# A change to a kernel

A Trainium2 kernel in raw Bass. Each change is traced through the code before it is run; then its result is given, and at the end why.

## The inputs

From the reference program:

~~~python
D_MODEL = 1024
BATCH = 1
SEQ = 256
DEPTH = 2
GRID_W = 64
CTX_LEN = 256
LN_EPS = 1e-5
D_CONV = 512
CONV_WIDTH = 31
N_Q_HEADS = 8
N_KV_HEADS = 2
HEAD_DIM = 64
WINDOW = 128
BLOCK = 128
ROPE_BASE = 10000.0
D_ATTN = N_Q_HEADS * HEAD_DIM
D_KV = N_KV_HEADS * HEAD_DIM
N_MLSTM_HEADS = 4
MLSTM_HEAD_DIM = 128
D_MLSTM = N_MLSTM_HEADS * MLSTM_HEAD_DIM
CHUNK = 64
N_GATE_COLS = 2 * 2 * N_MLSTM_HEADS
N_BRANCHES = 3
IN_SPLITS = (2 * D_CONV, D_ATTN, D_KV, D_KV, D_MLSTM, D_MLSTM, D_MLSTM, D_MLSTM, N_GATE_COLS, N_BRANCHES * D_MODEL)
D_IN = 2 * D_CONV + D_ATTN + 2 * D_KV + 4 * D_MLSTM + N_GATE_COLS + N_BRANCHES * D_MODEL
N_EXPERTS = 16
N_GROUPS = 4
EXPERTS_PER_GROUP = N_EXPERTS // N_GROUPS
TOP_K = 2
D_EXPERT = 512
kernel_name = "hybrid_conv_swa_mlstm_moe_dit"
_drawn_inputs = setup_inputs
def setup_inputs(seed: int = 0) -> dict:
    key = jax.random.key(seed)
    ks = iter(jax.random.split(key, 40))
    f32 = jnp.float32
    def nrm(shape, scale):
        return jax.random.normal(next(ks), shape, f32) * scale
    D = D_MODEL
    beta = (8.0 * DEPTH) ** -0.25
    f_bias = jnp.linspace(3.0, 6.0, N_MLSTM_HEADS, dtype=f32)
    ig_b = nrm((DEPTH, 2, N_MLSTM_HEADS), 0.1)
    fg_b = f_bias + nrm((DEPTH, 2, N_MLSTM_HEADS), 0.1)
    return {
        "x": nrm((BATCH, SEQ, D), 1.0),
        "c": nrm((BATCH, D), 1.0),
        "ctx": nrm((BATCH, CTX_LEN, D), 1.0),
        "c_ctx": nrm((D,), 1.0),
        "ln_in_g": 1.0 + nrm((D,), 0.02),
        "ln_in_b": nrm((D,), 0.02),
        "w_router": nrm((D, N_EXPERTS), D ** -0.5),
        "b_router": nrm((N_EXPERTS,), 0.01),
        "w_mod": nrm((DEPTH, D, 6 * D), D ** -0.5),
        "b_mod": nrm((DEPTH, 6 * D), 0.02),
        "w_in": nrm((DEPTH, D, D_IN), D ** -0.5),
        "conv_w": nrm((DEPTH, CONV_WIDTH, D_CONV), CONV_WIDTH ** -0.5),
        "conv_b": nrm((DEPTH, D_CONV), 0.02),
        "conv_ln_g": 1.0 + nrm((DEPTH, D_CONV), 0.02),
        "conv_ln_b": nrm((DEPTH, D_CONV), 0.02),
        "w_a_out": nrm((DEPTH, D_CONV, D), D_CONV ** -0.5),
        "attn_sink": nrm((DEPTH, N_Q_HEADS), 0.5),
        "w_b_out": nrm((DEPTH, D_ATTN, D), D_ATTN ** -0.5),
        "mlstm_gate_b": jnp.stack([ig_b, fg_b], axis=2),
        "mlstm_norm_g": 1.0 + nrm((DEPTH, D_MLSTM), 0.02),
        "w_c_out": nrm((DEPTH, D_MLSTM, D), D_MLSTM ** -0.5),
        "w_out": nrm((DEPTH, D, D), beta * D ** -0.5),
        "ln1_g": 1.0 + nrm((DEPTH, D), 0.02),
        "ln1_b": nrm((DEPTH, D), 0.02),
        "moe_w_gu": nrm((DEPTH, N_EXPERTS, D, 2 * D_EXPERT), D ** -0.5),
        "moe_w_dn": nrm((DEPTH, N_EXPERTS, D_EXPERT, D), beta * D_EXPERT ** -0.5),
        "ln2_g": 1.0 + nrm((DEPTH, D), 0.02),
        "ln2_b": nrm((DEPTH, D), 0.02),
    }
def setup_inputs(seed=0):
    import zlib
    import numpy as np
    out = dict(_drawn_inputs(seed))
    spreads = {}
    factors = {'conv_b': 6.042,
     'conv_ln_g': 7.382,
     'conv_ln_b': 8.0,
     'attn_sink': 22.82,
     'mlstm_norm_g': 7.351}
    for name, (base, spread) in spreads.items():
        noise = np.random.default_rng([zlib.crc32(name.encode()), seed]).standard_normal(out[name].shape)
        drawn = base * np.exp(spread * noise) if base else spread * noise
        out[name] = __import__('jax').numpy.asarray(drawn.astype(out[name].dtype))
    for name, factor in factors.items():
        out[name] = (out[name] * factor).astype(out[name].dtype)
    return out
~~~

## The kernel

This version passes the check below. Parts that the changes do not touch are left out, as marked.

~~~python
from contextlib import ExitStack
import numpy as np
import concourse.bass as bass
from concourse import mybir
F32 = mybir.dt.float32
ALU = mybir.AluOpType
ACT = mybir.ActivationFunctionType
AX_X = mybir.AxisListType.X
P = 128
D = 1024
KD = D // P
DEPTH = 2
S_LAT, S_CTX = 256, 256
T = S_LAT + S_CTX
TT = T // P
D_CONV, TAPS = 512, 31
PAD = TAPS // 2
CT = D_CONV // P
NQ, NKV, DH = 8, 2, 64
NH, MH = 4, 128
WINDOW, GRID_W, ROPE_BASE = 128, 64, 10000.0
NE, NG, EPG, DE, TOP_K = 16, 4, 4, 512, 2
# ... lines 23 to 34 left out
SH1, SC1, G1, SH2, SC2, G2 = 0, 8, 16, 24, 32, 40
N_MOD = 6 * KD
# ... lines 37 to 39 left out
def attention_units(layer):
    return [(qt, h) for qt in range(token_tiles(layer)) for h in range(NQ)]
# ... lines 42 to 47 stand in the diff
    return [(0, n) for n in range(MOD_FIRST, N_MOD // 2)] + [(1, n) for n in range(N_MOD // 2)]
def first_modulation():
    return [(0, n) for n in range(MOD_FIRST)]
def modulation_step(slots, s):
    before = slots[s - 1:s] if s else []
# ... lines 53 to 80 left out
def on_scalar(which, h, k, tiles):
    if tiles == 2:
# ... lines 83 to 90 stand in the diff
        later = later_modulation(l)
        order += [("tr1", l, h, k) for h in range(TT // 2) for k in range(KD // 2)]
        for j in range(CT):
            order += [("val", l, j), ("gate", l, j)]
        order += [("v", l), ("ig", l)]
        order += [("qk", l, t) for t in (4, 5, 0, 1, 2, 3)]
        order += [("perm", l, t) for t in range(6)]
# ... lines 98 to 105 stand in the diff
            order += [("PT", l, i - 2)] if 0 <= i - 2 < n else []
            order += [("PV", l, i - 3)] if 0 <= i - 3 < n else []
            order += modulation_step(later, i) if i < n else []
        order += [("yb_rows", l, t) for t in range(nt)]
        order += [("cols", l)]
# ... lines 111 to 158 left out
def build(nc, a, out):
    order, place = psum_order()
    with ExitStack() as ctx:
# ... lines 162 to 164 left out
        uT = sb("uT", [P, KD, T])
# ... lines 166 to 168 left out
        convT = sb("convT", [P, CT, T])
# ... lines 170 to 174 left out
        yab = sb("yab", [P, 8, T])
        wgate = sb("wgate", [P, KD, P])
        wrouter = sb("wrouter", [P, KD, 32])
        ident = sb("ident", [P, P])
        perm = sb("perm", [P, P])
        before = sb("before", [P, P])
# ... lines 181 to 184 left out
        ones_mean = sb("ones_mean", [P, P])
        smallT = sb("smallT", [P, DEPTH, N_MOD + 12])
        cT = sb("cT", [P, KD, 32])
        select = sb("select", [P, NE])
        lnT = sb("lnT", [P, 2 * DEPTH, 2, KD])
        fold = sb("fold", [P, 2 * DEPTH, 2, KD, 2])
        cwT = sb("cwT", [P, DEPTH, CT, TAPS])
# ... lines 192 to 202 left out
        mv = sb("mv", [P, TT, 2])
# ... lines 204 to 231 left out
        cw_rows = arena[0:TAPS, 0:DEPTH, :]
        small_rows = arena[0:N_MOD + 12, 2, 0:DEPTH * P].rearrange("r (l c) -> r l c", l=DEPTH)
        c_rows = arena[0:16, 3, 0:P]
        norm_rows = arena[0:32 * DEPTH, 4, 0:P]
        flat = arena[:, :, :].rearrange("p a b -> p (a b)")
        sq = flat[:, 0:CT * T].rearrange("p (a b) -> p a b", a=CT)
        grow = arena
# ... lines 239 to 264 left out
        def sem(name):
            return ctx.enter_context(nc.semaphore(name))
        ready = [sem(f"psum_ready{b}") for b in range(BANKS)]
# ... lines 268 to 274 stand in the diff
        first_scaled = sem("first_choice_scaled")
        x_loaded = [sem(f"x_loaded{h}") for h in range(2)]
        ln_loaded = sem("ln_rows_loaded")
        wgate_loaded = sem("wgate_loaded")
        wgate_cleared = sem("wgate_cleared")
        consts_set = sem("consts_set")
        c_ready = sem("c_ready")
        h_ready = sem("h_ready")
        ln_var, ln_std = sem("ln_var"), sem("ln_std")
        conv_ready, sq_ready, scaled_ready, ya_ready = (sem("conv_ready"), sem("conv_squares"), sem("conv_scaled"),
                                                        sem("ya_ready"))
        rope_ready = sem("rope_ready")
        yb_done = sem("attention_done")
        gate_x, gate_l, gate_m, gate_em = sem("gate_negabs"), sem("gate_softplus"), sem("gate_m"), sem("gate_exp_m")
        s_ready, p_exp, p_ready = sem("scores_ready"), sem("probs_exp"), sem("probs_ready")
        tri_ready = sem("tri_ready")
        hc_ready, hsq_ready, hvar, hstd, hn_ready = (sem("head_centered"), sem("head_squares"), sem("head_var"),
                                                     sem("head_std"), sem("head_normed"))
        merged_ready = sem("merged_ready")
        ROLE = {"x0": 0, "x1": 1, "g": 2, "h": 3, "u": 4, "d0": 5, "d1": 6}
        blk_ready = {r: sem(f"block_{r}_ready") for r in ROLE}
        blk_drained = {r: sem(f"block_{r}_drained") for r in ROLE}
        x_blk_loaded = [sem(f"block_tokens_loaded{u}") for u in range(2)]
        y_stored = [sem(f"block_output_stored{u}") for u in range(2)]
        picked, counted = sem("choices_ready"), sem("slots_ready")
        scattered = sem("tokens_scattered")
        gathered = [sem(f"outputs_gathered{t}") for t in range(TT)]
        zeros_set = sem("zeros_set")
        dve_chain, act_chain, out_sent = sem("dve_chain"), sem("act_chain"), sem("out_sent")
        def bank(*key):
            return psum[place[key][0]]
        def wait_ready(eng, *key):
            eng.wait_ge(ready[place[key][0]], place[key][1] + 1)
        def wait_bank(pe, *key):
            if place[key][1] > 0:
                pe.wait_ge(drained[place[key][0]], place[key][1])
        def wait_drained(eng, *key):
            eng.wait_ge(drained[place[key][0]], place[key][1] + 1)
        def ready_of(*key):
            return ready[place[key][0]]
        def drained_of(*key):
            return drained[place[key][0]]
        blk_base = [sum(n_blocks[:l]) for l in range(DEPTH)]
        xblk_base = [sum(n_blocks[:l]) + l for l in range(DEPTH)]
# ... lines 319 to 327 left out
        def slot8(s):
            return ring[:, s, :].rearrange("p (k n) -> p k n", k=KD)
# ... lines 330 to 332 left out
        for l in range(DEPTH):
# ... lines 334 to 361 left out
            nb = n_blocks[l]
# ... lines 363 to 370 left out
        def slot_of(*key):
            return index[key] % NS
        def wait_slot(eng, *key):
            eng.wait_ge(loaded[index[key] % NS], 32 * (index[key] // NS + 1))
        block = ctx.enter_context(nc.Block())
        @block.sync
        def _(sp):
            def load(key, offset=None):
                s = index[key] % NS
                w8, w4 = slot8(s), slot4(s)
                kind, l = key[0], key[1]
                if kind == "mod":
                    n = key[2]
                    src = wmod[l][:, :, bass.ds(n * 256, 256)]
# ... lines 385 to 412 left out
                else:
                    e, x = offset, key[3]
                    half = int(x[1])
                    if x[0] == "d":
                        src = a["moe_w_dn"][l, e].rearrange("(k p) n -> p k n", p=P)[:, :, half * 512:half * 512 + 512]
                    else:
                        c = "gu".index(x[0]) * DE
                        src = a["moe_w_gu"][l, e].rearrange("(k p) n -> p k n", p=P)[:, 4 * half:4 * half + 4, c:c + DE]
                    pairs = [(w4[:, 2 * g:2 * g + 2, :], src[:, 2 * g:2 * g + 2, :]) for g in range(2)]
                for dst, src in pairs:
                    sp.dma_start(dst, src).then_inc(loaded[s], 16)
            def load_when_free(key, offset=None):
                n = index[key]
                if n >= NS:
                    sp.wait_ge(stream[n - NS][1], stream[n - NS][2])
                load(key, offset)
# ... lines 429 to 434 left out
            while at < len(keys):
                key = keys[at]
                l = key[1]
                if key[0] == "moe":
                    nb = n_blocks[l]
# ... lines 440 to 449 stand in the diff
                    def weights_and_tokens(b, first, i):
                        e, e_before = expert(b), expert(b - 1)
                        for x in ("g0", "g1", "u0", "u1", "d0", "d1"):
                            k = ("moe", l, first, x)
# ... lines 454 to 456 left out
                        sp.wait_ge(blk_ready["x1"], b + (xblk_base[l] + 1))
# ... lines 458 to 467 left out
                else:
                    load_when_free(key)
                    at += 1
            sp.wait_ge(h_ready, sum(NORM_TILES))
            sp.dma_start(out.rearrange("b (t p) d -> p (b t) d", p=P), H[:, 0:2, :]).then_inc(out_sent, 16)
# ... lines 473 to 495 stand in the diff
            setup.append((block_row[:, :], a["k_blocks"]))
            setup.append((band[:, :, :], a["k_band"]))
            setup.append((tri[:, :, :], a["k_tri"]))
            setup.append((wrouter[:, :, 0:NE], a["w_router"].rearrange("(k p) n -> p k n", p=P)))
            setup.append((b_router[:, :], a["b_router"].partition_broadcast(P)))
            for l in range(DEPTH):
                setup.append((sink[:, l, :], a["attn_sink"][l].partition_broadcast(P)))
                setup.append((norm_g[:, l, :], a["mlstm_norm_g"][l].partition_broadcast(P)))
                for typ in range(2):
                    for d in range(2):
                        r = 64 * typ + 32 * d
# ... lines 507 to 513 stand in the diff
                pool.wait_ge(rows_used, w)
                for x, dst in (("g", ln_g), ("b", ln_b)):
                    pool.dma_start(dst, a[f"ln{2 - w % 2}_{x}"][(w - 1) // 2].partition_broadcast(P))\
                        .then_inc(ln_loaded, 16)
            def route_and_combine(l):
                nt, nb = token_tiles(l), n_blocks[l]
# ... lines 520 to 531 left out
                def store(b, u):
                    for r in ("d0", "d1"):
                        pool.wait_ge(blk_drained[r], b + (blk_base[l] + 1))
                    pool.dma_start(ys[bass.ds(b * CAP, CAP), :], y_blk[:, u, :]).then_inc(y_stored[u], 16)
                with pool.Fori(0, (nb - 1) // 2) as i:
# ... lines 537 to 546 stand in the diff
                for t in range(nt):
                    for c, dst in enumerate((y_first, y_second)):
# ... lines 549 to 554 stand in the diff
                pool.dma_start(H[:, 2 * tile:2 * tile + 2, :],
                               a[name].rearrange("b (t p) d -> p (b t) d", p=P)).then_inc(x_loaded[tile], 16)
# ... lines 557 to 559 left out
            for dst, src in setup:
                pool.dma_start(dst, src).then_inc(setup_loaded, 16)
            for l in range(DEPTH):
# ... lines 563 to 571 left out
                if l == 0:
# ... lines 573 to 575 left out
                    nb = n_blocks[0] + 2
# ... lines 577 to 586 left out
            pool.wait_ge(setup_loaded, SETUP)
# ... lines 588 to 590 left out
        def _(pe):
            def mm(dst, lhsT, rhs, start=True, stop=True):
# ... lines 593 to 613 stand in the diff
                def modulation(slots, s):
                    if 1 <= s <= len(slots):
# ... lines 616 to 622 left out
                    if s < len(slots):
# ... lines 624 to 626 left out
                        w = slot8(slot_of("mod", *x))
                        for k in range(KD):
                            q = 32 * (k % 4)
# ... lines 630 to 637 stand in the diff
                    pe.wait_ge(h_ready, 2 * (norm_halves(2 * l + which) + h + 1))
                    for k in range(KD // 2):
# ... lines 640 to 662 left out
                w = slot8(slot_of("v", l))
                wait_bank(pe, "v", l)
                for t in range(TT):
                    for k in range(KD):
# ... lines 667 to 672 stand in the diff
                pe.wait_ge(k_copy_loaded, 32 * (l + 1))
                for g in range(NKV):
                    by_channel(slot8(slot_of("kk", l)), g * P, T, "qk", l, 4 + g)
# ... lines 676 to 679 left out
                for t in range(6):
                    wait_drained(pe, "qk", l, t)
                    wait_bank(pe, "perm", l, t)
                    done(mm(bank("perm", l, t)[:, 0:S_LAT], perm[:, :], qkT[:, t, 0:S_LAT]), "perm", l, t)
                for c in range(4):
# ... lines 685 to 707 stand in the diff
                    if i < len(units):
                        qt, h = units[i]
# ... lines 710 to 747 left out
                for i in range(8):
                    src = grow[0:64, 5 if i < 4 else 6, (i % 4) * P:(i % 4 + 1) * P]
# ... lines 750 to 756 left out
                for i in range(len(UNITS) + 2):
# ... lines 758 to 769 left out
                    if 0 <= i - 2 < len(UNITS):
# ... lines 771 to 773 left out
                        for half in range(nt // 2):
                            wait_bank(pe, "hv", l, m, half)
                            for t in (2 * half, 2 * half + 1):
                                tiles = scan_tiles(t, d)
# ... lines 778 to 908 left out
                def down(b, u, first, i):
                    pe.wait_ge(blk_drained["h"], b + (blk_base[l] + 1))
                    for half in range(2):
# ... lines 912 to 918 left out
                        last.then_inc(blk_ready[role], 1)
                def block_products(b, first, i):
                    u = first % 2
                    x_transposes(b + 1, 1 - u, i + (first + 1) // 2)
                    for r in ("x0", "x1"):
                        pe.wait_ge(blk_drained[r], b + (xblk_base[l] + 1))
# ... lines 925 to 930 left out
                nb = n_blocks[l]
# ... lines 932 to 938 left out
                for r in ROLE:
                    pe.wait_ge(blk_drained[r], xblk_base[l] + nb + 1 if r[0] == "x" else blk_base[l] + nb)
        @block.scalar
        def _(act):
            chain = [0]
            def link(ins):
                chain[0] += 1
# ... lines 946 to 954 stand in the diff
                f(sd[:, 2 * h:2 * h + 2], mv[:, 2 * h:2 * h + 2, 1], ACT.Sqrt, bias=eps[:, :]).then_inc(ln_std, 1)
            act.wait_ge(consts_set, 1)
            for h in range(TT // 2):
                norm_std(0, h)
            for l in range(DEPTH):
# ... lines 960 to 962 left out
                def modulation(slots, s):
                    if s < len(slots):
# ... lines 965 to 968 left out
                        f(mod_rows[:, x[1] % 2, :], bank("mod", *x)[:, 0:256], ACT.Copy)\
                            .then_inc(drained_of("mod", *x), 1)
# ... lines 971 to 973 left out
                def modulate(which, h, k):
# ... lines 975 to 978 left out
                    for c in range(2):
                        x = 2 * k + c
                        last = f(uT[:, x, h * 256:(h + 1) * 256], bank(*key)[:, c * 256:(c + 1) * 256], ACT.Identity,
                                 bias=fold[:, 2 * l + which, 1, x, h:h + 1], scale=fold[:, 2 * l + which, 0, x, h:h + 1])
                    last.then_inc(drained_of(*key), 1)
# ... lines 984 to 996 left out
                for j in range(CT):
# ... lines 998 to 1000 left out
                    f(arena[:, 4 + j % 2, 0:n], bank("gate", l, j)[:, 0:n], ACT.Sigmoid).then_inc(drained_of("gate", l, j), 1)
                wait_ready(act, "v", l)
                f(v_tok[:, :, :], bank("v", l)[:, :].rearrange("p (t d) -> p t d", t=TT), ACT.Copy)\
                    .then_inc(drained_of("v", l), 1)
                for t in (4, 5, 0, 1, 2, 3):
                    w = T if t >= 4 else n
                    wait_ready(act, "qk", l, t)
                    f(qkT[:, t, 0:w], bank("qk", l, t)[:, 0:w], ACT.Copy).then_inc(drained_of("qk", l, t), 1)
                for t in range(6):
                    wait_ready(act, "perm", l, t)
                    f(arena[:, t // 2, (t % 2) * S_LAT:(t % 2 + 1) * S_LAT], bank("perm", l, t)[:, 0:S_LAT], ACT.Copy)\
                        .then_inc(drained_of("perm", l, t), 1)
                for t in range(8):
                    w = n if t < 4 else T
# ... lines 1015 to 1050 stand in the diff
                        qt, h = units[i]
                        k0, k1 = key_range(qt)
                        act.wait_ge(s_ready, n_att[l] + i + 1)
                        f(s_buf[:, i % 3, k0:k1], s_buf[:, i % 3, k0:k1], ACT.Exp, bias=a_max[:, i % 3, 1:2],
# ... lines 1055 to 1057 left out
                    if 0 <= i - 2 < len(units):
# ... lines 1059 to 1063 left out
                        f(s_buf[:, 3 + m % 2, k0:k1], bank("PT", l, m)[:, k0:k1], ACT.Copy)\
                            .then_inc(drained_of("PT", l, m), 1)
                    if i < len(units):
                        modulation(later, i)
                for t in range(nt):
                    wait_ready(act, "yb_rows", l, t)
                    f(yab[:, 4:8, t * P:(t + 1) * P], bank("yb_rows", l, t)[:, :].rearrange("p (c q) -> p c q", c=4),
                      ACT.Copy).then_inc(drained_of("yb_rows", l, t), 1)
                for i in range(len(UNITS)):
# ... lines 1073 to 1077 left out
                    for s in range(TT):
                        if s < nt:
                            last = f(w_buf[:, 4 * (i % 2) + s, s * P:(s + 1) * P], tri_buf[:, i % 2, s, :], ACT.Exp)
                        for t0, t1 in scan_ranges(s, d, n):
                            last = f(w_buf[:, 4 * (i % 2) + s, t0:t1], bank("bm", l, i)[:, t0:t1], ACT.Exp,
                                     bias=gate_cols[:, s, r:r + 1])
# ... lines 1084 to 1136 left out
                nb = n_blocks[l]
                act.wait_ge(rows_used, 2 * l + 2)
# ... lines 1139 to 1148 left out
                for t in range(nt):
                    act.wait_ge(gathered[t], 32 * (l + 1))
                    f(y_first[:, t, :], y_first[:, t, :], ACT.Copy, scale=r_w[:, 0, t:t + 1]).then_inc(first_scaled, 1)
            norm_std(2 * DEPTH, 0)
        @block.vector
        def _(dve):
            v = nc.vector
            chain = [0]
            def link(ins):
                chain[0] += 1
                ins.then_inc(dve_chain, 1)
                dve.wait_ge(dve_chain, chain[0])
# ... lines 1161 to 1163 left out
            v.memset(ones_mean[:, :], 1.0 / D_CONV).then_inc(consts_set, 1)
            v.memset(wgate[:, :, :], 0.0).then_inc(wgate_cleared, 1)
            v.memset(mv_tok[:, :, :, MH:MH + 1], 1.0)
# ... lines 1167 to 1184 stand in the diff
                    v.bn_stats(st[:, t, 0:6], H[:, t, 0:512])
                    link(v.bn_stats(st[:, t, 6:12], H[:, t, 512:1024]))
                    last = v.bn_aggr(mv[:, t, :], st[:, t, :])
# ... lines 1188 to 1198 left out
            def gain_and_bias(w):
                l, which = divmod(w, 2)
                dve.wait_ge(ln_loaded, 32 * (w + 1))
                for t in range(NORM_TILES[w]):
                    if t % 2 == 0:
                        wait_ready(dve, "tr2" if which else "tr1", l, t // 2, KD // 2 - 1)
# ... lines 1205 to 1209 left out
                ins.then_inc(rows_used, 1)
                dve.wait_ge(rows_used, w + 1)
            def fold_norm(w):
                l, which = divmod(w, 2)
                sh, sc = (SH1, SC1) if which == 0 else (SH2, SC2)
                scale, shift = modT[:, l, sc:sc + KD, :], modT[:, l, sh:sh + KD, :]
# ... lines 1216 to 1218 left out
                v.tensor_tensor(fold[:, w, 1, :, :], fold[:, w, 1, :, :], shift, ALU.add).then_inc(folded, 1)
# ... lines 1220 to 1224 left out
                for bk, use in uses.items():
                    dve.wait_ge(drained[bk], use)
# ... lines 1227 to 1232 stand in the diff
                streams = nt // 2
                def modulation(slots, s):
                    if 1 <= s <= len(slots):
                        m, x = slots[s - 1]
                        wait_ready(dve, "modt", m, x)
                        v.tensor_tensor(modT[:, m, 2 * x:2 * x + 2, :],
                                        bank("modt", m, x)[:, 0:4].rearrange("p (m c) -> p m c", c=2),
                                        smallT[:, m, 2 * x:2 * x + 2].unsqueeze(2).broadcast_to([P, 2, 2]), ALU.add)\
                            .then_inc(drained_of("modt", m, x), 1)
# ... lines 1242 to 1248 left out
                def modulate(which):
                    dve.wait_ge(folded, 2 * l + which + 1)
                    tiles = nt if which else TT
# ... lines 1252 to 1265 left out
                for j in range(CT):
                    wait_ready(dve, "val", l, j)
                    wait_drained(dve, "gate", l, j)
                    v.tensor_tensor(upad[:, j, 0:streams, PAD:PAD + S_LAT],
                                    bank("val", l, j)[:, 0:n].rearrange("p (s t) -> p s t", s=streams),
                                    arena[:, 4 + j % 2, 0:n].rearrange("p (s t) -> p s t", s=streams), ALU.mult)\
                        .then_inc(drained_of("val", l, j), 1)
# ... lines 1273 to 1275 left out
                v.tensor_scalar(grow[:, 7, :], bank("ig", l)[:, :], gate_bias[:, l:l + 1], None, ALU.add)\
                    .then_inc(drained_of("ig", l), 1)
                wait_drained(dve, "ig", l)
                cv = convT[:, :, :].rearrange("p j (s t) -> p j s t", s=2)
                for w in range(TAPS):
                    for j in range(CT):
                        src = upad[:, j, 0:streams, w:w + S_LAT]
# ... lines 1283 to 1290 left out
                last.then_inc(conv_ready, 1)
                for t in range(6):
                    wait_drained(dve, "perm", l, t)
                    partner = arena[:, t // 2, (t % 2) * S_LAT:(t % 2 + 1) * S_LAT]
                    v.tensor_tensor(partner, partner, rope[:, 1, :], ALU.mult)
# ... lines 1296 to 1309 stand in the diff
                dve.wait_ge(gate_l, l + 1)
                link(v.scalar_tensor_tensor(grow[0:64, 0, :], grow[0:64, 0, :], 0.0, grow[0:64, 3, :],
                                            ALU.min, ALU.subtract))
                def reorder(dst, src, back):
# ... lines 1314 to 1327 left out
                link(v.tensor_tensor(grow[0:64, 2, :], grow[0:64, 2, :], grow[0:64, 3, :], ALU.subtract))
                link(v.tensor_tensor_scan(grow[0:64, 0, :], grow[0:64, 2, :], grow[0:64, 2, :], 0.0, ALU.max, ALU.max))
                link(v.tensor_tensor(grow[0:64, 3, :], grow[0:64, 3, :], grow[0:64, 0, :], ALU.add))
                link(v.tensor_scalar(grow[0:64, 0, :], grow[0:64, 0, :], -1.0, None, ALU.mult))
                reorder(negM_tok[:, :], grow[0:64, 0, :], True)
# ... lines 1333 to 1338 stand in the diff
                        qt, h = units[i]
                        k0, k1 = key_range(qt)
# ... lines 1341 to 1345 left out
                            ins = v.scalar_tensor_tensor(s_buf[:, b, :], bank("S", l, i)[:, :], A_SCALE, band[:, qt, :],
                                                         ALU.mult, ALU.add)
                        else:
                            ins = v.tensor_scalar(s_buf[:, b, k0:k1], bank("S", l, i)[:, k0:k1], A_SCALE, None, ALU.mult)
                        ins.then_inc(drained_of("S", l, i), 1)
# ... lines 1351 to 1354 left out
                    if 0 <= i - 1 < len(units):
# ... lines 1356 to 1360 left out
                        v.reciprocal(a_rden[:, m % 4, :], a_sum[:, b, 2:3]).then_inc(p_ready, 1)
                    if 0 <= i - 3 < len(units):
# ... lines 1363 to 1366 left out
                        if m == 0:
                            dve.wait_ge(ya_ready, CT * (l + 1))
# ... lines 1369 to 1396 left out
                def outputs(i):
                    h, d = UNITS[i]
                    r = 32 * d + h
                    for half in range(nt // 2):
# ... lines 1401 to 1407 left out
                        for t in range(2):
                            dst = hacc[:, 2 * half + t, h, :]
                            src = b[:, t * (MH + 1):t * (MH + 1) + MH]
# ... lines 1411 to 1444 left out
                for j in range(KD):
                    for b, (key, gkey) in enumerate((("ya", "bga"), ("yb", "bgb"), ("yc_", "bgc"))):
                        wait_ready(dve, key, l, j)
                        wait_drained(dve, gkey, l, j)
                        dst = merged[:, j, 0:n] if b == 0 else sig[:, 6, 0:n]
# ... lines 1450 to 1517 left out
                v.tensor_scalar(r_cnt[:, 0:(nt + 1) * NE], bank("count", l)[:, 0:(nt + 1) * NE], float(D_CONV), None,
                                ALU.mult).then_inc(drained_of("count", l), 1)
# ... lines 1520 to 1547 left out
                    v.tensor_copy(xT_blk[:, u, 4:8, :], psum[ROLE["x1"]][:, :].rearrange("p (k t) -> p k t", k=4))\
# ... lines 1549 to 1561 left out
                nb = n_blocks[l]
# ... lines 1563 to 1602 left out
~~~

## The check

Each version is built for the chip and then run in the instruction-level simulator with its race detector on. The run must end, and the outputs must be finite and agree with the reference within bounds. A version can fail by a data race, a semaphore race, a deadlock, NaN or inf, wrong values, a read of memory that it has not written, or a refusal by the build. The simulator fills memory that was never written with NaN and refuses most reads of bytes that still belong to an earlier tile.

## Change 1, to the kernel above

~~~diff
--- before.py
+++ after.py
@@ -42,6 +42,7 @@
 def key_range(qt):
     return (0, T) if qt < S_LAT // P else (S_LAT, T)
 MOD_FIRST = 8
+PREP_STEP = 4
 def later_modulation(layer):
     if layer:
         return []
@@ -83,8 +84,9 @@
         return k % 2 == 1
     return h == 0 or (which == 0 and k % 2 == 1)
 def psum_order():
-    order = [("prep",)]
+    order = [("c",)]
     for s in range(MOD_FIRST + 1):
+        order += [("prep",)] if s == PREP_STEP else []
         order += modulation_step(first_modulation(), s)
     for l in range(DEPTH):
         nt = token_tiles(l)
@@ -98,8 +100,9 @@
         order += [("mqk", l, t) for t in range(8)]
         order += [("mv", l, c, h) for c in range(2) for h in range(TT // 2)]
         order += [("mean", l)]
-        order += [("mo", l, c, h) for c in range(2) for h in range(nt // 2)]
+        order += [("mo", l, 0, h) for h in range(nt // 2)]
         order += [("var", l)]
+        order += [("mo", l, 1, h) for h in range(nt // 2)]
         n = len(attention_units(l))
         for i in range(n + 3):
             order += [("S", l, i)] if i < n else []
@@ -268,7 +271,7 @@
         drained = [sem(f"psum_drained{b}") for b in range(BANKS)]
         loaded = [sem(f"slot_loaded{s}") for s in range(NS)]
         k_copy_loaded = sem("k_copy_loaded")
-        rows_loaded = sem("small_rows_loaded")
+        c_rows_loaded, rows_loaded = sem("c_rows_loaded"), sem("small_rows_loaded")
         setup_loaded = sem("setup_loaded")
         folded = sem("norm_and_modulation_folded")
         rows_used = sem("ln_rows_used")
@@ -440,10 +443,12 @@
                     base = index[("moe", l, 0, "g0")]
                     sp.wait_ge(counted, l + 1)
                     e = expert(0)
-                    for x in ("g0", "g1", "u0", "u1"):
+                    for x in ("g0", "g1"):
                         load_when_free(("moe", l, 0, x), e)
                     sp.wait_ge(scattered, 16 * sum(2 * token_tiles(x) for x in range(l + 1)))
                     load_tokens(l, 0, 0)
+                    for x in ("u0", "u1"):
+                        load_when_free(("moe", l, 0, x), e)
                     load_tokens(l, 1, 1)
                     sp.wait_ge(blk_ready["x1"], xblk_base[l] + 1)
                     load_tokens(l, 2, 0)
@@ -473,23 +478,22 @@
             sp.wait_ge(out_sent, 16)
             for u in range(2):
                 sp.wait_ge(x_blk_loaded[u], 16 * loads_before(DEPTH, u))
-        setup, small = [], []
+        setup, small, first_small = [], [], []
         def row_pairs():
-            small.append((ident[:, :], a["k_ident"]))
-            for l in range(DEPTH):
-                small.append((small_rows[0:N_MOD, l, :], a["b_mod"][l].rearrange("(r c) -> r c", c=P)))
-                for i, n in enumerate(("conv_b", "conv_ln_g", "conv_ln_b")):
-                    small.append((small_rows[N_MOD + 4 * i:N_MOD + 4 * i + 4, l, :],
-                                  a[n][l].rearrange("(r c) -> r c", c=P)))
-                small.append((cw_rows[:, l, :], a["conv_w"][l]))
-            setup.append((select[:, :], a["k_select"]))
+            first_small.append((ident[:, :], a["k_ident"]))
+            first_small.append((c_rows[0:8, :], a["c"][0].rearrange("(r c) -> r c", c=P)))
+            first_small.append((c_rows[8:16, :], a["c_ctx"].rearrange("(r c) -> r c", c=P)))
+            first_small.append((select[:, :], a["k_select"]))
+            small.append((small_rows[0:N_MOD, :, :], a["b_mod"].rearrange("l (r c) -> r l c", c=P)))
+            for i, n in enumerate(("conv_b", "conv_ln_g", "conv_ln_b")):
+                small.append((small_rows[N_MOD + 4 * i:N_MOD + 4 * i + 4, :, :],
+                              a[n].rearrange("l (r c) -> r l c", c=P)))
+            small.append((cw_rows[:, :, :], a["conv_w"].rearrange("l w c -> w l c")))
             for w in range(2 * DEPTH):
                 g, b = ("ln_in_g", "ln_in_b") if w == 0 else (("ln2_g", "ln1_g")[w % 2], ("ln2_b", "ln1_b")[w % 2])
                 for i, x in enumerate((g, b)):
                     src = a[x] if w == 0 else a[x][(w - 1) // 2]
                     small.append((norm_rows[16 * w + 8 * i:16 * w + 8 * i + 8, :], src.rearrange("(r c) -> r c", c=P)))
-            small.append((c_rows[0:8, :], a["c"][0].rearrange("(r c) -> r c", c=P)))
-            small.append((c_rows[8:16, :], a["c_ctx"].rearrange("(r c) -> r c", c=P)))
             setup.append((perm[:, :], a["k_perm"]))
             setup.append((rope[:, :, :], a["k_rope"]))
             setup.append((before[:, :], a["k_before"]))
@@ -507,7 +511,7 @@
                         setup.append((gate_bias[r:r + NH, l:l + 1],
                                       a["mlstm_gate_b"][l, d, typ].rearrange("(h o) -> h o", o=1)))
         row_pairs()
-        SETUP, SMALL = 16 * len(setup), 16 * len(small)
+        SETUP, SMALL, FIRST_SMALL = 16 * len(setup), 16 * len(small), 16 * len(first_small)
         @block.gpsimd
         def _(pool):
             def load_norm_rows(w):
@@ -537,10 +541,6 @@
                     for u in range(2):
                         store(i * 2 + u, u)
                 store(nb - 1, (nb - 1) % 2)
-                for r, count in (("x0", xblk_base[l] + nb + 1), ("x1", xblk_base[l] + nb + 1)):
-                    pool.wait_ge(blk_drained[r], count)
-                pool.wait_ge(blk_ready["u"], blk_base[l] + nb)
-                load_norm_rows(2 * l + 2)
                 pool.wait_ge(scattered, 16 * sum(2 * token_tiles(x) for x in range(l + 1)))
                 for u in range(2):
                     pool.wait_ge(y_stored[u], 16 * stores_before(l + 1, u))
@@ -549,6 +549,10 @@
                         pool.indirect_dma_start(dst[:, t, :], None, ys,
                                                 bass.IndirectOffsetOnAxis(slot_id[:, c, t:t + 1], 0))\
                             .then_inc(gathered[t], 16)
+                for r, count in (("x0", xblk_base[l] + nb + 1), ("x1", xblk_base[l] + nb + 1)):
+                    pool.wait_ge(blk_drained[r], count)
+                pool.wait_ge(blk_ready["u"], blk_base[l] + nb)
+                load_norm_rows(2 * l + 2)
                 for t in range(nt):
                     pool.wait_ge(gathered[t], 32 * (l + 1))
             for tile, (name, n) in enumerate((("x", S_LAT // P), ("ctx", S_CTX // P))):
@@ -593,21 +597,22 @@
                 return nc.tensor.matmul(dst, lhsT, rhs, start=start, stop=stop)
             def done(ins, *key):
                 ins.then_inc(ready_of(*key), 1)
-            pe.wait_ge(rows_loaded, SMALL)
-            prep = bank("prep")
-            n_small = N_MOD + 12
-            for l in range(DEPTH):
-                nc.tensor.transpose(prep[:, l * n_small:(l + 1) * n_small], small_rows[:, l, :],
-                                    ident[0:n_small, 0:n_small])
-            nc.tensor.transpose(prep[:, 120:136], c_rows, ident[0:16, 0:16])
-            for l in range(DEPTH):
-                for j in range(CT):
-                    o = 136 + (l * CT + j) * TAPS
-                    last = nc.tensor.transpose(prep[:, o:o + TAPS], cw_rows[:, l, j * P:(j + 1) * P],
-                                               ident[0:TAPS, 0:TAPS])
-            last = nc.tensor.transpose(prep[:, 384:384 + 32 * DEPTH], norm_rows, ident[0:32 * DEPTH, 0:32 * DEPTH])
-            done(last, "prep")
-            pe.wait_ge(setup_loaded, SETUP)
+            pe.wait_ge(c_rows_loaded, FIRST_SMALL)
+            done(nc.tensor.transpose(bank("c")[:, 0:16], c_rows, ident[0:16, 0:16]), "c")
+            def small_rows_to_columns():
+                pe.wait_ge(rows_loaded, SMALL)
+                wait_bank(pe, "prep")
+                prep = bank("prep")
+                n_small = N_MOD + 12
+                for l in range(DEPTH):
+                    nc.tensor.transpose(prep[:, l * n_small:(l + 1) * n_small], small_rows[:, l, :],
+                                        ident[0:n_small, 0:n_small])
+                for l in range(DEPTH):
+                    for j in range(CT):
+                        o = 136 + (l * CT + j) * TAPS
+                        nc.tensor.transpose(prep[:, o:o + TAPS], cw_rows[:, l, j * P:(j + 1) * P], ident[0:TAPS, 0:TAPS])
+                done(nc.tensor.transpose(prep[:, 384:384 + 32 * DEPTH], norm_rows, ident[0:32 * DEPTH, 0:32 * DEPTH]),
+                     "prep")
             for l in range(DEPTH):
                 nt = token_tiles(l)
                 n = nt * P
@@ -630,8 +635,10 @@
                             last = mm(bank("mod", *x)[q:q + 32, 0:256], cT[:, k, :], w[:, k, :], k < 4, k >= 4)
                         done(last, "mod", *x)
                 if l == 0:
-                    pe.wait_ge(c_ready, 2)
+                    pe.wait_ge(c_ready, 1)
                     for s in range(MOD_FIRST + 1):
+                        if s == PREP_STEP:
+                            small_rows_to_columns()
                         modulation(first_modulation(), s)
                 later = later_modulation(l)
                 def transposes(which, h):
@@ -667,6 +674,7 @@
                         last = mm(bank("v", l)[:, t * P:(t + 1) * P], uT[:, k, t * P:(t + 1) * P], w[:, k, 0:P],
                                   k == 0, k == KD - 1)
                 done(last, "v", l)
+                pe.wait_ge(setup_loaded, SETUP)
                 pe.wait_ge(wgate_loaded, 64 * (l + 1))
                 by_channel(wgate, 0, T, "ig", l)
                 wait_slot(pe, "kk", l)
@@ -685,23 +693,29 @@
                     wait_slot(pe, "mqk", l, c)
                     for g in range(2):
                         by_channel(slot8(slot_of("mqk", l, c)), g * P, n if c < 2 else T, "mqk", l, 2 * c + g)
-                for kind, tiles, norm, src, src_ready in (("mv", TT, "mean", convT, conv_ready),
-                                                          ("mo", nt, "var", sq, sq_ready)):
-                    for c in range(2):
-                        wait_slot(pe, kind, l, c)
-                        w = slot8(slot_of(kind, l, c))
-                        for h in range(tiles // 2):
-                            wait_bank(pe, kind, l, c, h)
-                            for t in (2 * h, 2 * h + 1):
-                                for k in range(KD):
-                                    last = mm(bank(kind, l, c, h)[:, (t % 2) * 256:(t % 2 + 1) * 256],
-                                              uT[:, k, t * P:(t + 1) * P], w[:, k, :], k == 0, k == KD - 1)
-                            done(last, kind, l, c, h)
-                    pe.wait_ge(src_ready, l + 1)
-                    wait_bank(pe, norm, l)
+                def by_token(kind, c, tiles):
+                    wait_slot(pe, kind, l, c)
+                    w = slot8(slot_of(kind, l, c))
+                    for h in range(tiles // 2):
+                        wait_bank(pe, kind, l, c, h)
+                        for t in (2 * h, 2 * h + 1):
+                            for k in range(KD):
+                                last = mm(bank(kind, l, c, h)[:, (t % 2) * 256:(t % 2 + 1) * 256],
+                                          uT[:, k, t * P:(t + 1) * P], w[:, k, :], k == 0, k == KD - 1)
+                        done(last, kind, l, c, h)
+                def conv_norm(key, src):
+                    wait_bank(pe, key, l)
                     for j in range(CT):
-                        last = mm(bank(norm, l)[:, 0:n], ones_mean[:, :], src[:, j, 0:n], j == 0, j == CT - 1)
-                    done(last, norm, l)
+                        last = mm(bank(key, l)[:, 0:n], ones_mean[:, :], src[:, j, 0:n], j == 0, j == CT - 1)
+                    done(last, key, l)
+                by_token("mv", 0, TT)
+                by_token("mv", 1, TT)
+                pe.wait_ge(conv_ready, l + 1)
+                conv_norm("mean", convT)
+                by_token("mo", 0, nt)
+                pe.wait_ge(sq_ready, l + 1)
+                conv_norm("var", sq)
+                by_token("mo", 1, nt)
                 units = attention_units(l)
                 pe.wait_ge(rope_ready, 6 * (l + 1))
                 for i in range(len(units) + 3):
@@ -946,9 +960,11 @@
                 ins.then_inc(act_chain, 1)
                 act.wait_ge(act_chain, chain[0])
             f = nc.scalar.activation
+            for dst, src in first_small:
+                act.dma_start(dst, src).then_inc(c_rows_loaded, 16)
             for dst, src in small:
                 act.dma_start(dst, src).then_inc(rows_loaded, 16)
-            act.wait_ge(c_ready, 1)
+            wait_drained(act, "c")
             f(cT[:, :, 0:2], cT[:, :, 0:2], ACT.Silu).then_inc(c_ready, 1)
             def norm_std(w, h):
                 act.wait_ge(ln_var, norm_halves(w) + h + 1)
@@ -1015,36 +1031,40 @@
                     wait_ready(act, "mqk", l, t)
                     f(mqk[:, t, 0:w], bank("mqk", l, t)[:, 0:w], ACT.Copy,
                       scale=1.0 if t < 4 else K_SCALE).then_inc(drained_of("mqk", l, t), 1)
-                for c in range(2):
+                def values(c):
                     for h in range(TT // 2):
                         wait_ready(act, "mv", l, c, h)
                         key = ("mv", l, c, h)
                         f(mv_tok[:, 2 * h:2 * h + 2, 2 * c:2 * c + 2, 0:MH],
                           bank(*key)[:, :].rearrange("p (t g d) -> p t g d", t=2, g=2), ACT.Copy)\
                             .then_inc(drained_of(*key), 1)
-                wait_drained(act, "mean", l)
-                f(sq[:, :, 0:n], convT[:, :, 0:n], ACT.Square).then_inc(sq_ready, 1)
-                act.wait_ge(rows_used, 2 * l + 1)
-                for c in range(2):
+                def output_gates(c):
                     for h in range(nt // 2):
                         key = ("mo", l, c, h)
                         wait_ready(act, *key)
                         f(mo_tok[:, 2 * h:2 * h + 2, 2 * c:2 * c + 2, :],
                           bank(*key)[:, :].rearrange("p (t g d) -> p t g d", t=2, g=2), ACT.Sigmoid)\
                             .then_inc(drained_of(*key), 1)
+                values(0)
+                act.wait_ge(gate_x, l + 1)
+                link(f(grow[0:64, 2, :], grow[0:64, 1, :], ACT.Exp))
+                f(grow[0:64, 3, :], grow[0:64, 2, :], ACT.Ln, bias=1.0).then_inc(gate_l, 1)
+                values(1)
+                act.wait_ge(gate_m, l + 1)
+                f(grow[0:64, 6, :], grow[0:64, 4, :], ACT.Exp, scale=-1.0).then_inc(gate_em, 1)
+                wait_drained(act, "mean", l)
+                f(sq[:, :, 0:n], convT[:, :, 0:n], ACT.Square).then_inc(sq_ready, 1)
+                act.wait_ge(rows_used, 2 * l + 1)
+                output_gates(0)
                 for u in range(2):
                     act.wait_ge(y_stored[u], 16)
                 wait_ready(act, "var", l)
                 f(yab[:, 0, 0:n], bank("var", l)[:, 0:n], ACT.Sqrt, bias=eps[:, :]).then_inc(drained_of("var", l), 1)
+                output_gates(1)
                 act.wait_ge(scaled_ready, l + 1)
                 for j in range(CT):
                     f(yab[:, j, 0:n], convT[:, j, 0:n], ACT.Silu, bias=smallT[:, l, N_MOD + 8 + j:N_MOD + 9 + j],
                       scale=smallT[:, l, N_MOD + 4 + j:N_MOD + 5 + j]).then_inc(ya_ready, 1)
-                act.wait_ge(gate_x, l + 1)
-                link(f(grow[0:64, 2, :], grow[0:64, 1, :], ACT.Exp))
-                f(grow[0:64, 3, :], grow[0:64, 2, :], ACT.Ln, bias=1.0).then_inc(gate_l, 1)
-                act.wait_ge(gate_m, l + 1)
-                f(grow[0:64, 6, :], grow[0:64, 4, :], ACT.Exp, scale=-1.0).then_inc(gate_em, 1)
                 units = attention_units(l)
                 for i in range(len(units) + 2):
                     if i < len(units):
@@ -1167,18 +1187,10 @@
             v.memset(zeros, 0.0).then_inc(zeros_set, 1)
             v.memset(ones_blk[:, :], 1.0)
             link(v.memset(ones_row[:, :], 1.0))
-            wait_ready(dve, "prep")
-            prep = bank("prep")
-            v.tensor_copy(lnT[:, :, :, :], prep[:, 384:384 + 32 * DEPTH].rearrange("p (w i k) -> p w i k", w=2 * DEPTH, i=2))
-            v.tensor_copy(smallT[:, :, :], prep[:, 0:120].rearrange("p (l c) -> p l c", l=DEPTH))
             link(v.memset(cT[:, :, :], 0.0))
-            v.tensor_copy(cT[:, :, 0:2], prep[:, 120:136].rearrange("p (c k) -> p k c", c=2)).then_inc(c_ready, 1)
-            v.tensor_copy(cwT[:, :, :, :], prep[:, 136:136 + 8 * TAPS].rearrange("p (l j w) -> p l j w", l=DEPTH, j=CT))\
-                .then_inc(drained_of("prep"), 1)
-            dve.wait_ge(drained_of("prep"), 1)
-            for sc in (SC1, SC2):
-                last = v.tensor_scalar(smallT[:, :, sc:sc + KD], smallT[:, :, sc:sc + KD], 1.0, None, ALU.add)
-            link(last)
+            wait_ready(dve, "c")
+            v.tensor_copy(cT[:, :, 0:2], bank("c")[:, 0:16].rearrange("p (c k) -> p k c", c=2))\
+                .then_inc(drained_of("c"), 1)
             def norm_half(w, h):
                 pair = (2 * h, 2 * h + 1)
                 for t in pair:
@@ -1227,6 +1239,16 @@
             for h in range(TT // 2):
                 dve.wait_ge(x_loaded[h], 16)
                 norm_half(0, h)
+            wait_ready(dve, "prep")
+            prep = bank("prep")
+            v.tensor_copy(lnT[:, :, :, :], prep[:, 384:384 + 32 * DEPTH].rearrange("p (w i k) -> p w i k", w=2 * DEPTH, i=2))
+            v.tensor_copy(smallT[:, :, :], prep[:, 0:120].rearrange("p (l c) -> p l c", l=DEPTH))
+            v.tensor_copy(cwT[:, :, :, :], prep[:, 136:136 + 8 * TAPS].rearrange("p (l j w) -> p l j w", l=DEPTH, j=CT))\
+                .then_inc(drained_of("prep"), 1)
+            dve.wait_ge(drained_of("prep"), 1)
+            for sc in (SC1, SC2):
+                last = v.tensor_scalar(smallT[:, :, sc:sc + KD], smallT[:, :, sc:sc + KD], 1.0, None, ALU.add)
+            link(last)
             for l in range(DEPTH):
                 nt = token_tiles(l)
                 n = nt * P
@@ -1296,14 +1318,6 @@
                     link(v.tensor_tensor(qkT[:, t, 0:S_LAT], qkT[:, t, 0:S_LAT], rope[:, 0, :], ALU.mult))
                     v.tensor_tensor(qkT[:, t, 0:S_LAT], qkT[:, t, 0:S_LAT], partner, ALU.add).then_inc(rope_ready, 1)
                 dve.wait_ge(rope_ready, 6 * (l + 1))
-                wait_ready(dve, "mean", l)
-                v.tensor_tensor(convT[:, :, 0:n], convT[:, :, 0:n],
-                                bank("mean", l)[:, 0:n].unsqueeze(1).broadcast_to([P, CT, n]), ALU.subtract)\
-                    .then_inc(drained_of("mean", l), 1)
-                wait_drained(dve, "var", l)
-                link(v.reciprocal(yab[:, 0, 0:n], yab[:, 0, 0:n]))
-                v.tensor_tensor(convT[:, :, 0:n], convT[:, :, 0:n],
-                                yab[:, 0:1, 0:n].broadcast_to([P, CT, n]), ALU.mult).then_inc(scaled_ready, 1)
                 link(v.tensor_copy(grow[0:64, 0, :], grow[64:128, 7, :]))
                 link(v.tensor_scalar(grow[0:64, 1, :], grow[0:64, 0, :], -1.0, None, ALU.mult))
                 v.tensor_tensor(grow[0:64, 1, :], grow[0:64, 0, :], grow[0:64, 1, :], ALU.min).then_inc(gate_x, 1)
@@ -1333,6 +1347,14 @@
                 reorder(grow[0:64, 5, :], grow[0:64, 2, :], True)
                 reorder(grow[0:64, 4, :], grow[0:64, 3, :], True).then_inc(gate_m, 1)
                 dve.wait_ge(gate_m, l + 1)
+                wait_ready(dve, "mean", l)
+                v.tensor_tensor(convT[:, :, 0:n], convT[:, :, 0:n],
+                                bank("mean", l)[:, 0:n].unsqueeze(1).broadcast_to([P, CT, n]), ALU.subtract)\
+                    .then_inc(drained_of("mean", l), 1)
+                wait_drained(dve, "var", l)
+                link(v.reciprocal(yab[:, 0, 0:n], yab[:, 0, 0:n]))
+                v.tensor_tensor(convT[:, :, 0:n], convT[:, :, 0:n],
+                                yab[:, 0:1, 0:n].broadcast_to([P, CT, n]), ALU.mult).then_inc(scaled_ready, 1)
                 units = attention_units(l)
                 for i in range(len(units) + 3):
                     if i < len(units):
~~~

### Trace

1. Hunks in diff order.
 - `PREP_STEP = 4` is added. PSUM order gains `("c",)` first, and `("prep",)` moves to step 4. `mo` is split around `var`.
 - Semaphore `c_rows_loaded` is added.
 - SP: the first token load, `load_tokens(l, 0, 0)`, goes between the g and u weights.
 - `small` is split into `first_small` (ident, c rows, select) and `small` with merged layer DMAs.
 - Pool: gathers come before `load_norm_rows`.
 - PE: a `c` transpose is added, `small_rows_to_columns` is called at step 4, `c_ready` goes from 2 to 1, and the `setup_loaded` wait moves after `v`. `by_token` and `conv_norm` are interleaved.
 - ACT: `first_small` DMAs, `wait_drained(act, "c")`, and the gate activations move before `sq`.
 - DVE: `c` copy early, prep copies after the two `norm_half(0, h)` calls, gate chain before the mean/var work.

2. Constants. `c_rows` is `arena[0:16, 3, 0:P]`. The `small` DMAs write arena rows 0-1 (`cw_rows`), 2 (`small_rows`) and 4 (`norm_rows`), so they do not overlap `c_rows`. FIRST_SMALL = 16*4 = 64. Source shapes: b_mod `r l c` = 48x2x128 into `small_rows[0:48, :, :]`; conv_b 4x2x128; conv_w 31x2x512 into `arena[0:31, 0:2, :]`. All match. `ident` and `select` are both covered by PE's `pe.wait_ge(c_rows_loaded, FIRST_SMALL)`.

3. The setup wait. Which setup buffers might be read before PE's new wait? The list is perm, rope, before, blocks, band, tri, wrouter, b_router, sink, norm_g, gate_bias. The first visible reader is DVE's `gate_bias` at `ig`, and PE issues `ig` after `pe.wait_ge(setup_loaded, SETUP)`. Rope is read after perm, which follows. `tr1`, `val`, `gate` and `v` name none of these in the printed lines.

4. Start-up cycle. DVE now waits for `prep` before it drains any `modt`; can PE reach step 4? PE's keys before prep are c, then one key at s=0 (mod), then two each (modt, mod) at s=1, 2, 3. That is 1+1+6 = 8 keys. With eight PSUM banks taken in turn, none of the eight needs a DVE drain to free its bank. ACT drains `mod` after `norm_std(0, h)`, which needs only DVE statistics. Prep is the ninth key, and it waits for the drain of `c`, which DVE gives early: `.then_inc(drained_of("c"), 1)`. No cycle appears under that placement. The placement code is left out.

5. Count on that bank. Prep is the ninth key with at most eight banks, so in rotation it is the second use of bank 0: place("c") = (0, 0), place("prep") = (0, 1). PE: `wait_bank(pe, "prep")` waits drained[0] >= 1. DVE: `wait_ready(dve, "prep")` waits ready[0] >= 2. Both helpers follow the use number.

6. The literal wait does not. The moved DVE block keeps `dve.wait_ge(drained_of("prep"), 1)`. In the old kernel prep was the first key, so its drain took the semaphore from 0 to 1, and the wait held DVE until the `cwT` copy had completed. Now the `c` copy has already set drained[0] = 1, and the prep copy raises it to 2. The wait for 1 is met at once and holds nothing.

7. Does anything else order what follows? Sequence on DVE: `v.tensor_copy(lnT...)`, `v.tensor_copy(smallT[:, :, :], prep[:, 0:120]...)`, `v.tensor_copy(cwT...)` with the increment, the empty wait, then `v.tensor_scalar(smallT[:, :, sc:sc + KD], smallT[:, :, sc:sc + KD], 1.0, ...)`. The last reads and rewrites smallT columns 8-15 and 32-39 of both layers, just written by the second copy. No `link` sits on the copies, and `wait_ready` is before them. The Trainium skill's vector engine page says a same-engine read-after-write is not made safe by the drain and needs a semaphore. It also says that one intervening DVE op removed the staleness in its measurement, so the value may come out right here because of the cwT copy. The race detector, however, looks for ordering, and this code puts `link` or a self-wait at its visible same-engine dependences. The smallT write and read are left unordered.

8. Could prep land on a fresh bank, making the literal valid? That would need two of the eight earlier keys to share a bank. Two `modt` sharing would need a DVE drain that DVE cannot give before prep. Other pairs, such as two `mod` or a key reusing `c`, could share, but not under rotation over eight banks. The hidden lines leave that open; rotation is the natural reading, and 8 keys before prep fits it exactly.

9. Arena reuse in the gate move. `sq` is `flat[:, 0:CT * T]`, arena rows 0-3, while grow rows 0-7 hold the gate chain. ACT writes `sq` after `act.wait_ge(gate_m, l + 1)`, and the increment is on the last `reorder`, after the DVE uses of rows 0-3. Rows 5 and 6, which PE transposes later, are outside `sq`. Row 4 is read by ACT for `gate_em`. `negM_tok` has its own name and its allocation is left out. Rope partners in rows 0-2 are consumed before `dve.wait_ge(rope_ready, 6 * (l + 1))`.

10. Gate and conv cycle. ACT: values(0), gate_x, gate_l, values(1), gate_m, mean drained, sq, output_gates(0), var, output_gates(1). PE: mv 0, mv 1, mean, mo 0, var, mo 1. DVE: gate_x, gate_l, gate_m, mean, var. Each wait is fed by something earlier in the other streams, and PE order equals `psum_order`. For layer 1 (nt = 2, one half) the same holds.

11. Pool. The gathers lose the waits on x0/x1 drained and on `blk_ready["u"]`, which move with `load_norm_rows`. The gathers still wait for both `y_stored`, and each store waited for d0/d1 drained, so the last down product is finished. Where `y_first` lies is left out; no visible line shows a conflict.

12. SP. Tokens are loaded after `scattered`, as before; the u loads keep their own `stream` waits and ring order. No cycle is visible.

13. Weighing. The fault met first is the stale count in `dve.wait_ge(drained_of("prep"), 1)`: under rotation it is empty on every schedule, leaving the smallT copy and the smallT `tensor_scalar` unordered. It should be reported as a data race, at start-up before layer 0. The remaining doubt is the unseen bank placement and how the detector treats an intervening DVE instruction.

Verdict before the run: it fails with a data race (chance of passing: 13 in 100).

### Result

The version failed with a data race.

~~~text
RaceCondition: Single-core race (core 0)
READ(smallT) without proper synchronization with prior op WRITE(smallT) which is DVE instruction #31, but this READ is only synchronized with DVE instructions through #27.
Prior Instruction I-7170 : DVE TensorCopy out=[dt.float32@smallT_set:[[120, 128], [1, 120]]] in=[dt.float32@psum0_set:[[512, 128], [1, 120]]] 
Current Instruction I-7173 : DVE TensorScalarPtr wait:S[psum_drained0]>=1 out=[dt.float32@smallT_set+8:[[120, 128], [60, 2], [1, 8]]] in=[dt.float32@smallT_set+8:[[120, 128], [60, 2], [1, 8]], 1] op0=AluOpType.add reverse0=False op1=AluOpType.bypass reverse1=False apply_transpose=False is_tensor_scalar_addr=False is_scalar_tensor_tensor=False is_tensor_tensor_scan=False negate_second_output=False 
~~~

## Trying a fix

Steps 6 and 7 found it: I-7170 is the `smallT` copy, I-7173 the `tensor_scalar`, and `psum_drained0>=1` the literal wait already met by `c`, covering DVE only through #27, not #31. The wait must count prep's own drain; `wait_drained` derives that from `place`.

~~~diff
--- before.py
+++ after.py
@@ -1246,5 +1246,5 @@
             v.tensor_copy(cwT[:, :, :, :], prep[:, 136:136 + 8 * TAPS].rearrange("p (l j w) -> p l j w", l=DEPTH, j=CT))\
                 .then_inc(drained_of("prep"), 1)
-            dve.wait_ge(drained_of("prep"), 1)
+            wait_drained(dve, "prep")
             for sc in (SC1, SC2):
                 last = v.tensor_scalar(smallT[:, :, sc:sc + KD], smallT[:, :, sc:sc + KD], 1.0, None, ALU.add)
~~~

`wait_drained` waits for prep's use number plus one, so the `cwT` copy's increment is counted and the earlier `smallT` copy completes before the `tensor_scalar`. The increment stands ahead of the wait on the same engine, so no deadlock is added. No other literal drain count of a moved key is printed. The remaining risk is a second fault the start-up stop hid, chiefly the gathers moved ahead of the x0, x1 and u waits, where `y_first` is left out. Chance of passing: 77 in 100.

The patched version passed the check.

The run confirms that the computed count orders the `smallT` copy before its reader, though not on a chip, where it was not run. The patch cures the fault and gives nothing up. "Already met by `c`" rests on left-out placement. "covering DVE only through #27" credits the wrong wait: the two `norm_half` calls print twelve DVE instructions after c's copy, so that copy lies before #27, and a later self-wait likely gives that bound.

## Why change 1 failed

The deciding rule, as the race detector's message applies it: on VectorE a read after a write of the same bytes needs a wait or an explicit drain that covers the write; the Trainium skill's vector engine page says that the automatic DRAIN after each op does not make a same-engine read-after-write safe. That page also measured that one intervening DVE op removes the staleness, and the `cwT` copy stands between. Harm on a chip is therefore possible but not settled; not run.

In the passing kernel, `order = [("prep",)]` made prep the first use of its bank, so the literal 1 was its own drain.

The trace in hindsight. The forecast was right, and step 6 decided it. The message settles the doubt of step 8: the literal wait on prep's own bank did not cover prep's copies, so an earlier key shares that bank. That this key is `c`, like steps 4, 5 and 8, rests on a guessed rotation over eight banks; the placement lines are left out. The recount of 8 keys before prep (1 + 1 + 6) holds if `modulation_step` adds one key at s = 0 and two at each of s = 1 to 3; its body is only partly printed. Step 1 is wrong on one point: the diff takes `select` from `setup`, not from `small`. Step 11 leaned on the unseen place of `y_first`; the patched version keeps that reordering and passed, in simulation only.

To carry over. When a new use is put ahead of an old one on a counted semaphore, or a block is moved behind other uses, recompute every literal count that waits on it, and check that the wait cannot be met by the earlier use's increment alone, unless something else orders the data that it guards.
